# A change to a kernel

A Trainium2 kernel in Tile. Each change is traced through the code before it is run; then its result is given, and at the end why.

## The inputs

From the reference program:

~~~python
D_MODEL = 2048
BATCH = 1
SEQ = 256
DEPTH = 1
HEAD_DIM = 128
DIL_GROUPS = ((128, 1), (512, 4), (2048, 16))
HEADS_PER_DIL_GROUP = 4
N_HEADS_A = HEADS_PER_DIL_GROUP * len(DIL_GROUPS)
N_HEADS_B = 4
WIDTH_A = N_HEADS_A * HEAD_DIM
WIDTH_B = N_HEADS_B * HEAD_DIM
A_OUT = HEADS_PER_DIL_GROUP * HEAD_DIM
D_IN = 3 * WIDTH_A + 3 * WIDTH_B + 2 * D_MODEL
D_FF = 5632
CONV_WIDTH = 3
PLE_DIM = 256
BLOCK = 128
RMS_EPS = 1e-6
ALIBI_MAX = 8.0
N_Q_HEADS = 16
N_KV_HEADS = 2
HEAD_DIM_2 = 64
Q_PER_KV = N_Q_HEADS // N_KV_HEADS
WINDOW = 128
ATTN_WIDTH = N_Q_HEADS * HEAD_DIM_2
KV_WIDTH = N_KV_HEADS * HEAD_DIM_2
SSM_GROUP = 16
SSM_GROUPS = 32
SSM_WIDTH = SSM_GROUP * SSM_GROUPS
SSM_STATE = 64
DT_MIN = 0.001
DT_MAX = 0.1
IN_COLS = ATTN_WIDTH + 2 * KV_WIDTH + SSM_WIDTH + 2 * D_MODEL
NEG_BIG = -1e30
_drawn_inputs = setup_inputs
def setup_inputs(seed=0):
    out = dict(first_inputs(seed))
    for name, value in second_inputs(seed + 1).items():
        if name != "x":
            out[name + "_2"] = value
    return out
def setup_inputs(seed=0):
    import zlib
    import numpy as np
    out = dict(_drawn_inputs(seed))
    spreads = {}
    factors = {'conv_b': 6.741,
     'attn_norm_g_2': 8.0,
     'b_in_2': 8.0,
     'attn_sinks_2': 8.0,
     'ssm_a_re_2': 64.0,
     'ssm_a_im_2': 64.0,
     'ssm_log_dt_2': 64.0,
     'ssm_b_re_2': 64.0,
     'ssm_b_im_2': 64.0,
     'ssm_c_re_2': 64.0,
     'ssm_c_im_2': 64.0,
     'b_glu_2': 8.0,
     'ffn_norm_g_2': 5.733,
     'conv_b_2': 8.0,
     'final_norm_g_2': 7.775}
    for name, (base, spread) in spreads.items():
        noise = np.random.default_rng([zlib.crc32(name.encode()), seed]).standard_normal(out[name].shape)
        drawn = base * np.exp(spread * noise) if base else spread * noise
        out[name] = __import__('jax').numpy.asarray(drawn.astype(out[name].dtype))
    for name, factor in factors.items():
        out[name] = (out[name] * factor).astype(out[name].dtype)
    return out
~~~

## The kernel

This version passes the check below. Parts that the changes do not touch are left out, as marked.

~~~python
import math
from collections import deque
from contextlib import ExitStack
import numpy as np
import concourse.bass as bass
import concourse.tile as tile
from concourse import mybir
F32 = mybir.dt.float32
F32R = mybir.dt.float32r
BF16 = mybir.dt.bfloat16
I32 = mybir.dt.int32
AF = mybir.ActivationFunctionType
OP = mybir.AluOpType
AX = mybir.AxisListType
PSUM = bass.MemoryType.PSUM
D = 2048
DFF = 5632
EPS = 1e-6
BIG = 3e32
NB = DFF // 512
RAW_BUFS = 3
HL_BUFS = 4
LEAD = 3
T4_BUFS = 27
SLOW_BUDGET = 1.7
DEBT = 4.0
WARM = (4, 2, 3)
FIRST_SIZES = [1, 1, 2, 2, 2]
X_PIECES = {0: [0], 2: [1], 3: [2], 4: [3], 5: [4, 5], 6: [6, 7]}
BG_AT_ONCE = 2
def shape_constants():
    i = np.arange(128)
    d = (i[:, None] - i[None, :]).astype(np.float64)
    blocks = []
    for dil in (1, 4, 16):
        diag = np.where((d >= 0) & (d % dil == 0), d, BIG)
        off = d + 128
        off = np.where((off % dil == 0) & ((off <= 128) if dil == 1 else True), off, BIG)
        blocks += [off, diag]
    tri = (i[:, None] >= i[None, :]).astype(np.float64)
    ones = np.ones((128, 128))
    before = np.where(i[:, None] < i[None, :], 0.0, -1e30)
    neg = np.concatenate([before, np.zeros((128, 128)), before], 1)
    diag2 = np.where(d >= 0, d, BIG)
    off2 = np.where(d < 0, d + 128, BIG)
    par = np.zeros((128, 128))
    par[:, 0] = (i // 16) % 2 == 0
    par[:, 1] = (i // 16) % 2 == 1
    return np.concatenate(blocks + [tri, ones, neg, off2, diag2, np.eye(128), par], 1).astype(np.float32)
C_DIST, C_TRI, C_ONES, C_NEG, C_D2, C_ID, C_PAR = 0, 768, 896, 1024, 1408, 1664, 1792
SLOPES_1 = np.exp2(-8.0 * np.arange(1, 13, dtype=np.float32) / np.float32(12)).astype(np.float32)
SLOPES_2 = np.exp2(-8.0 * np.arange(1, 17, dtype=np.float32) / np.float32(16)).astype(np.float32)
def operand(x):
    return x[:, 0], x[:, 1], x
class Unit:
    def __init__(self, chunks, n, evac, pre=None, turned=False, mid=None, tail=0):
        self.mid, self.tail, self.kept = mid, tail, []
        self.chunks, self.n, self.evac, self.pre, self.turned = chunks, n, evac, pre, turned
        self.kh = 1024 // n if turned else 2
        self.banks = n // 128 if turned else 2
    def matmuls(self, nc, ps, ops, hi, lo, first, end, left):
        nk, n = len(ops), self.n
        if left < self.tail:
            self.kept.append((ops, hi, lo, first, end))
            for t in range(2 if end else 0):
                for x in self.kept:
                    self.products(nc, ps, *x, [(k, t) for k in range(len(x[0]))])
                if t == 0:
                    self.mid(ps)
            return
        order = [(k, t) for k in range(nk) for t in range(self.banks)]
        if end:
            order.sort(key=lambda kt: kt[1])
        half = len(order) // 2
        self.products(nc, ps, ops, hi, lo, first, end, order[:half])
        if self.mid and end:
            self.mid(ps)
        self.products(nc, ps, ops, hi, lo, first, end, order[half:])
    def products(self, nc, ps, ops, hi, lo, first, end, order):
        nk, n = len(ops), self.n
        for k, t in order:
            xh, xl, both = ops[k]
            s = slice(t * 128, t * 128 + 128)
            start, stop = first and k == 0, end and k == nk - 1
            if self.turned:
                nc.tensor.matmul(ps[t], hi[:, k, s], both, start=start, stop=False)
                nc.tensor.matmul(ps[t][:, 0:256], lo[:, k, s], xh, start=False, stop=stop)
            else:
                o = ps[t][:, :n]
                nc.tensor.matmul(o, xl[:, s], hi[:, k, :n], start=start, stop=False)
                nc.tensor.matmul(o, xh[:, s], hi[:, k, :n], start=False, stop=False)
                nc.tensor.matmul(o, xh[:, s], lo[:, k, :n], start=False, stop=stop)
class Prog:
    def __init__(self, tc, ctx, ins, out, tap=None):
        self.tc, self.nc, self.ins, self.out = tc, tc.nc, ins, out
        self.tap = tap or (lambda *a: None)
        pool = lambda name, bufs=1, **k: ctx.enter_context(tc.tile_pool(name=name, bufs=bufs, **k))
        self.p_raw = pool("raw", RAW_BUFS)
        self.p_hl = pool("hl", HL_BUFS)
        self.p_t4 = pool("t4", T4_BUFS)
        self.p_b16 = pool("b16", 2)
        self.p_row = pool("row", 2)
        self.p_sm = pool("sm", 4)
        self.p_c = pool("const", 1)
        self.p_acc = pool("acc", 4, space=PSUM)
        self.p_tp = pool("tp", 2, space=PSUM)
        self.p_ms = pool("ms", 2, space=PSUM)
        self.items = []
        self.fg = deque()
        self.bg = deque()
        self.slow = deque()
        self.born = {}
        self.hs = 0
        self.budget = SLOW_BUDGET
# ... lines 115 to 118 left out
    def name(self, s):
        self.n += 1
        return f"{s}_{self.n}"
    def t4(self, shape, dt=F32, name="t"):
        return self.p_t4.tile(shape, dt, name=self.name(name), tag="t4")
    def b16(self, shape, name="b"):
        return self.p_b16.tile(shape, F32, name=self.name(name), tag="b16")
    def sm(self, shape, name="s", dt=F32, bufs=4):
        return self.p_sm.tile(shape, dt, name=self.name(name), tag=f"sm{name}", bufs=bufs)
    def const(self, shape, name, dt=F32):
        return self.p_c.tile(shape, dt, name=name)
    def tp(self, shape):
        return self.p_tp.tile(shape, F32, name=self.name("tp"), tag="tp")
    def ms(self, shape):
        return self.p_ms.tile(shape, F32, name=self.name("ms"), tag="ms")
    def advance(self, q):
        while q:
            try:
                next(q[0])
                return
            except StopIteration:
                q.popleft()
    def job(self, gen):
        self.fg.append(gen)
        self.born[gen] = self.hs
    def charge(self, cost):
        self.budget -= cost
    def stage(self, q, job):
        try:
            self.charge(next(job) or 0)
        except StopIteration:
            q.remove(job)
    def step(self, moved):
        for _ in range(2 if len(self.fg) > 2 else 1):
            if not moved and self.fg and self.born[self.fg[0]] < self.hs:
                self.stage(self.fg, self.fg[0])
        for job in list(self.bg)[:self.at_once]:
            self.stage(self.bg, job)
        while self.slow and self.budget > 0:
            try:
                cost = next(self.slow[0])
            except StopIteration:
                self.slow.popleft()
                continue
            if not cost:
                break
            self.budget -= cost
        self.budget = min(SLOW_BUDGET, max(self.budget, -DEBT) + SLOW_BUDGET)
    def need(self, key):
        while key not in self.XT:
            if self.fg:
                self.advance(self.fg)
            else:
                assert self.bg or self.slow, f"nothing makes {key}"
                self.advance(self.bg or self.slow)
        return self.XT[key]
    def ahead(self, keys):
        moved = False
        for k in keys[self.hs:self.hs + 2]:
            if any(x not in self.XT for x in k):
                self.advance(self.fg)
                moved = True
        return moved
    def wait(self, *keys):
        while any(k not in self.XT for k in keys):
            yield
    def drain(self, q):
        while q:
            self.advance(q)
    def unit(self, w, k0, nk, n0, n, xt, evac, pre=None, sizes=None, turned=False, mid=None, tail=0):
        chunks, c = [], 0
        sizes = list(sizes or [])
        while c < nk:
            m = sizes.pop(0) if sizes else min(2048 // n if turned else 4, nk - c)
            chunks.append((w, k0 + c * 128, m, n0, n, [(xt, c + a) if isinstance(xt, str) else xt[c + a] for a in range(m)]))
            c += m
        self.items.append(Unit(chunks, n, evac, pre, turned, mid, tail))
    def call(self, fn):
        self.items.append(fn)
    def run(self, setup):
# ... lines 199 to 205 left out
        def dma(upto):
            while st["dma"] < min(upto, len(chunks)):
                i = st["dma"]
                w, k0, m, n0, n, _ = chunks[i][2]
                if i in self.pre_dma:
                    self.pre_dma[i]()
                kc = 2 * chunks[i][0].kh
                shape = [128, kc, 2048 // kc]
                raw = self.p_raw.tile(shape, F32, name=f"raw{i}", tag="raw")
                nc.sync.dma_start(raw[:, :m, :n], w[k0:k0 + m * 128, n0:n0 + n].rearrange("(k p) n -> p k n", p=128))
                raws[i] = raw
                st["dma"] += 1
        def split(upto):
            while st["half"] < min(upto, len(halves)):
# ... lines 220 to 224 left out
                hi = self.p_hl.tile([128, kh, 1024 // kh], F32R, name=f"hi{s}", tag="hi")
                lo = self.p_hl.tile([128, kh, 1024 // kh], F32R, name=f"lo{s}", tag="lo")
                raw = raws[ci][:, h:h + e, :n]
                nc.scalar.activation(hi[:, :e, :n], raw, AF.Copy)
                nc.vector.tensor_tensor(lo[:, :e, :n], raw, hi[:, :e, :n].bitcast(F32), op=OP.subtract)
                his[s], los[s] = hi, lo
                st["half"] += 1
                if h + kh >= m:
                    del raws[ci]
        dma(RAW_BUFS)
        for u in self.items:
            if not isinstance(u, Unit):
                u()
                continue
            if u.pre:
                u.pre()
            ps = None
            for i, c in enumerate(u.chunks):
                _, _, m, _, n, xt = c
                for h in range(0, m, u.kh):
                    ops = [self.need(x) for x in xt[h:h + u.kh]]
                    split(self.hs + 1)
                    if ps is None:
                        ps = [self.p_acc.tile([128, 512], F32, name=self.name("acc"), tag="acc")
                              for _ in range(u.banks)]
                    hi, lo = his.pop(self.hs), los.pop(self.hs)
                    end = i == len(u.chunks) - 1 and h + u.kh >= m
                    left = sum(-(-x[2] // u.kh) for x in u.chunks[i:]) - h // u.kh - 1
                    u.matmuls(nc, ps, ops, hi, lo, i == 0 and h == 0, end, left)
                    nxt = self.hs + min(LEAD, self.hs + 1) + 1
                    split(nxt)
                    dma((halves[nxt][0] if nxt < len(halves) else len(chunks)) + RAW_BUFS)
                    self.hs += 1
                    if end:
# ... lines 259 to 263 left out
    def transpose(self, out, in_):
        n = in_.shape[0]
        self.nc.tensor.transpose(out, in_, self.ident[:n, :n])
    def cols(self, specs, ahead=2, wait=3):
        nc = self.nc
        pend = deque()
        for spec in list(specs) + [None] * ahead:
            if spec is not None:
                rows, dst = spec
                r = self.p_row.tile([128, 128], F32, name=self.name("rows"), tag="rows", bufs=3)
# ... lines 274 to 276 left out
                pend.append((r, dst))
            if len(pend) > ahead or (spec is None and pend):
                r, dst = pend.popleft()
                n = dst.shape[1]
# ... lines 281 to 285 left out
    def row_bcast(self, vec):
        r = self.p_row.tile([128, 512], F32, name=self.name("gb"), tag="gb")
        n = vec.shape[-1]
        self.nc.gpsimd.dma_start(r[:, :n], bass.AP(tensor=vec.tensor, offset=vec.offset, ap=[[0, 128], [1, n]]))
        return r
    def split_to(self, dst, src):
        hi, lo = dst
        self.nc.scalar.activation(hi, src, AF.Copy)
        self.nc.vector.tensor_tensor(lo, src, hi.bitcast(F32), op=OP.subtract)
    def xt_job(self, name, kt0, X, gain=None, nk=4):
        nc = self.nc
        for a0 in range(0, nk, 2):
# ... lines 298 to 305 left out
            else:
                for a in range(m):
                    k = kt0 + a0 + a
                    nc.scalar.activation(xt[:, a, 0], ps[:, a], AF.Copy, scale=gain[:, k:k + 1])
                for a in range(m):
                    k = kt0 + a0 + a
# ... lines 312 to 316 left out
    def rstd_begin(self, ss):
        v = self.sm([128, 2], "v")
        self.nc.vector.tensor_reduce(v, ss[:, :, 0:3], axis=AX.X, op=OP.add)
        self.nc.vector.tensor_scalar(v, v, 0.5 / D, 0.5 * EPS, op0=OP.mult, op1=OP.add)
        return v
    def rstd(self, ss, v, name, urgent=True, cols=(0, 1)):
        nc = self.nc
# ... lines 324 to 332 left out
        for it in range(3):
# ... lines 334 to 345 left out
            y = y2
        return out
    def square(self, ss, t, j, x):
        junk = self.p_row.tile([128, 512], BF16, name=self.name("junk"), tag="junk", bufs=1)
        self.nc.scalar.activation(junk[:, :x.shape[-1]], x, AF.Square, accum_out=ss[:, t, j:j + 1])
    def rows(self, r):
        p = self.tp([128, 2, 128])
        for t in range(2):
            self.transpose(p[:, t], r[:, t:t + 1].to_broadcast([128, 128]))
        o = self.p_row.tile([128, 2, 128], F32, name=self.name("R"), tag="gb")
        self.nc.scalar.activation(o, p, AF.Copy)
        return o.rearrange("p t n -> p (t n)")[:, None, :].to_broadcast([128, 2, 256])
    def sum_parts(self, o, ps):
        for a in range(2):
            self.nc.scalar.activation(o[:, a], ps[a][:, 256:512], AF.Copy)
        for a in range(2):
            self.nc.vector.tensor_tensor(o[:, a], o[:, a], ps[a][:, 0:256], op=OP.add)
    def evac_scaled(self, ps, rstd, name):
        o = self.t4([128, 2, 512], name=name)
        for t in range(2):
            self.nc.scalar.activation(o[:, t, :], ps[t], AF.Copy, scale=rstd[:, t:t + 1])
        return o
def first_block(P):
    nc, I = P.nc, P.ins
    w_in = I["w_in"][0]
    S = {}
    C = I["shape_consts"]
    tok = lambda ap: ap.rearrange("(t p) n -> p t n", p=128)
    def setup():
# ... lines 375 to 377 left out
        P.ident = P.const([128, 128], "ident")
        nc.sync.dma_start(P.ident, C[:, C_ID:C_ID + 128])
        def warm_up(n):
            p = P.ms([128, 512])
            for _ in range(n):
                nc.tensor.matmul(p, warm[:, 0, :128], warm[:, 1], start=True, stop=True)
# ... lines 384 to 386 left out
        P.g_mix = P.const([128, 16], "g_mix")
        r = P.p_row.tile([128, 128], F32, name=P.name("rows"), tag="rows", bufs=3)
# ... lines 389 to 394 left out
        def before_first():
            P.advance(P.fg)
            warm_up(WARM[2])
        P.items.insert(0, before_first)
    def load_x(dst, n0, n):
        nc.sync.dma_start(dst[:, :, n0:n0 + n], tok(I["x"][0])[:, :, n0:n0 + n])
    def x_piece(i):
        for j in X_PIECES[i]:
            load_x(S["x"], 256 * j, 256)
    P.pre_dma = {i: (lambda i=i: x_piece(i)) for i in X_PIECES}
# ... lines 405 to 422 left out
    def columns():
        rows = lambda ap: ap.rearrange("o (r c) -> (o r) c", c=128)
        P.g_ffn = P.const([128, 16], "g_ffn")
        P.cw1 = P.const([128, 4, 88], "cw1")
        cw = I["conv_w"][0].rearrange("w (r c) -> w r c", c=128)
        specs = [(rows(I["g_ffn_pre"]), P.g_ffn)] + [(cw[w], P.cw1[:, w]) for w in range(3)]
        specs.append((rows(I["conv_b"]), P.cw1[:, 3]))
        yield from P.cols(specs + second_columns(P))
        nc.vector.tensor_scalar(P.bq, P.bq, 0.125, None, op0=OP.mult)
    def alloc_heads(key, how):
        def go():
            S[key] = how()
        return go
    def rows(q):
        if ("R", q) not in S:
            S["R", q] = P.rows(P.need("rstdq" if q else "rstd"))
        return S["R", q]
    def qk(key, n0, q, sizes=None):
        def evac(ps, i):
            o = S[key][:, 2 * i:2 * i + 2]
            P.sum_parts(o, ps)
            def job():
                nc.vector.tensor_tensor(o, o, rows(q), op=OP.mult)
                if i:
                    P.XT[key] = True
                yield
            P.job(job())
        def both(ps):
            for i in range(2):
                evac(ps[2 * i:2 * i + 2], i)
# ... lines 453 to 457 left out
    def vv(key, n0):
        def evac(ps):
            for t in range(2):
                nc.scalar.activation(S[key][:, t], ps[t], AF.Copy, scale=P.need("rstd")[:, t:t + 1])
            P.XT[key] = True
        P.unit(w_in, 0, 16, n0, 512, "u", evac)
    def heads4(name):
        return P.t4([128, 4, 256], name=name)
    def stick(h):
        yield from P.wait("qb", "kb")
# ... lines 468 to 471 left out
        yb = S["yb", h // 2]
        z = P.ms([128, 384])
        nc.tensor.matmul(z[:, 0:256], k[:, h, 0:128], q[:, h, :], start=True, stop=True)
        nc.tensor.matmul(z[:, 256:384], k[:, h, 128:256], q[:, h, 128:256], start=True, stop=True)
# ... lines 476 to 483 left out
        yield
        r = P.ms([128, 384])
        nc.tensor.matmul(r[:, 0:128], tri, sp[:, 0:128], start=True, stop=True)
        nc.tensor.matmul(r[:, 128:256], tri, sp[:, 128:256], start=True, stop=False)
# ... lines 488 to 494 left out
        v = S["vb"]
        o = P.ms([128, 256])
        hs = slice(h * 128, (h + 1) * 128)
        nc.tensor.matmul(o[:, 0:128], v[:, 0, hs], zm[:, 0:128], start=True, stop=True)
# ... lines 499 to 503 left out
    def start_stick():
        P.bg.extend(stick(h) for h in range(4))
    def dilated(s, qt):
        yield from P.wait(*[f"{c}a{g}" for g in range(3) for c in "qkv"])
        nk = 1 + qt
        n = 3 * nk * 128
        sc = P.t4([128, n], name="sc")
        qs = slice(qt * 128, (qt + 1) * 128)
        parts = [(0, 1, 2)] if qt == 0 else [(0, 1), (2,)]
        for part in parts:
            p = P.ms([128, len(part), nk * 128])
            for i, g in enumerate(part):
                nc.tensor.matmul(p[:, i], S[f"qa{g}"][:, s, qs], S[f"ka{g}"][:, s, 0:nk * 128], start=True, stop=True)
            for i, g in enumerate(part):
                c0 = g * 256
                sl = -float(SLOPES_1[4 * g + s])
                dist = S["cA"][:, c0 + 256 - nk * 128:c0 + 256]
                nc.vector.scalar_tensor_tensor(sc[:, g * nk * 128:(g + 1) * nk * 128], dist, sl, p[:, i],
                                               op0=OP.mult, op1=OP.add)
            yield
        m = P.sm([128, 3], "mx")
        nc.vector.tensor_reduce(m[:, 0:1], sc, axis=AX.X, op=OP.max, negate=True)
        nc.scalar.activation(sc, sc, AF.Exp, bias=m[:, 0:1], accum_out=m[:, 1:2])
        nc.vector.reciprocal(m[:, 2:3], m[:, 1:2])
        nc.vector.tensor_scalar(sc, sc, m[:, 2:3], None, op0=OP.mult)
        yield
        yield
        pt = P.t4([128, n], name="pt")
        for b0 in range(0, 3 * nk, 4):
            b1 = min(3 * nk, b0 + 4)
            p = P.ms([128, 512])
            for b in range(b0, b1):
                P.transpose(p[:, (b - b0) * 128:(b - b0 + 1) * 128], sc[:, b * 128:(b + 1) * 128])
            nc.scalar.activation(pt[:, b0 * 128:b1 * 128], p[:, :(b1 - b0) * 128], AF.Copy)
            yield
        if qt == 0 and s % 2 == 0:
            S["ya", s // 2] = P.t4([128, 2, 2, 256], F32R, "ya")
        ya = S["ya", s // 2][:, s % 2]
        o = P.ms([128, 128])
        for g in range(3):
            for b in range(nk):
                i = g * nk + b
                nc.tensor.matmul(o, S[f"va{g}"][:, b, s * 128:(s + 1) * 128], pt[:, i * 128:(i + 1) * 128],
                                 start=i == 0, stop=i == 3 * nk - 1)
        P.split_to((ya[:, 0, qs], ya[:, 1, qs]), o)
# ... lines 549 to 551 left out
    P.setup = setup
    for key, n0 in (("qb", 4608), ("kb", 5120)):
        P.call(alloc_heads(key, lambda key=key: heads4(key)))
# ... lines 555 to 559 left out
    def alloc_A():
        big = [P.b16([128, 4, 1024], "qkv") for _ in range(2)]
        for i, key in enumerate(A_keys):
            buf = big[i // 4][:, i % 4] if i < 8 else P.t4([128, 1024], name=key)
            S[key] = buf.rearrange("p (h t) -> p h t", h=2 if key[0] == "v" else 4)
# ... lines 565 to 571 left out
    def gate_unit(c, j):
        def evac(ps):
            gates[c, j] = P.evac_scaled(ps, P.need("rstd"), "g" + c)
        P.unit(w_in, 0, 16, 6144 + (2048 if c == "b" else 0) + 512 * j, 512, "u", evac)
    def branch(c, j):
        def pre():
            g = gates[c, j]
            nc.scalar.activation(g, g, AF.Sigmoid)
        def evac(ps):
            g = gates[c, j]
            for t in range(2):
                nc.vector.tensor_tensor(g[:, t], g[:, t], ps[t], op=OP.mult)
            if c == "b":
                ga = gates.pop(("a", j))
                nc.vector.tensor_tensor(ga, ga, g, op=OP.add)
                gates.pop(("b", j))
                P.job(P.xt_job("mix", 4 * j, ga))
# ... lines 589 to 599 left out
    def start_out():
        S["ss1"] = P.const([128, 2, 4], "ss1")
        S["ss2"] = P.const([128, 2, 4], "ss2")
        P.h = P.b16([128, 2, D], "h")
        for j in range(4):
            load_x(P.h, 512 * j, 512)
        pe = P.t4([128, 2, 256], name="p")
        nc.gpsimd.dma_start(pe, tok(I["p"][0, 0]))
        P.job(P.xt_job("p", 0, pe, nk=2))
    def out_unit(j):
        def pre():
            S["gb", j] = P.row_bcast(I["g_mix_post"][0, 512 * j:512 * (j + 1)])
        def evac(ps):
            f = fgs[j] = P.t4([128, 2, 512], name="fg")
            gb = S.pop(("gb", j))
            for t in range(2):
                P.square(S["ss1"], t, j, ps[t])
                if j == 3:
                    nc.scalar.activation(f[:, t], ps[t], AF.Copy)
            if j == 2:
                S["v1"] = P.rstd_begin(S["ss1"])
# ... lines 621 to 628 left out
    def normed(name, rstd, fs, gb, gain):
        def add(i):
            if i < 8:
                f, c = fs(i // 2), slice(256 * (i % 2), 256 * (i % 2) + 256)
                for t in range(2):
                    if i >= 6:
                        nc.vector.tensor_tensor(f[:, t, c], f[:, t, c], gb[:, c], op=OP.mult)
                    hi = P.h[:, t, 256 * i:256 * i + 256]
                    nc.vector.scalar_tensor_tensor(hi, f[:, t, c], rstd[:, t:t + 1], hi, op0=OP.mult, op1=OP.add)
# ... lines 638 to 641 left out
        for j in range(4):
            for i, _ in enumerate(P.xt_job(name, 4 * j, P.h[:, :, j * 512:(j + 1) * 512], gain)):
                add(2 * j + i + 2)
                if i == 1 and gain is not None:
                    for t in range(2):
                        P.square(S["ss2"], t, j, P.h[:, t, j * 512:(j + 1) * 512])
                yield
    def norm_job(gb):
        yield from normed("h", S["rstd1"], lambda j: fgs[j], gb, P.g_ffn)
        fgs.clear()
        P.XT["rstd_f"] = P.rstd(S["ss2"], P.rstd_begin(S["ss2"]), "rstd2", urgent=False)
        yield
    P.e = {}
    def e_unit(j):
        def evac(ps):
            P.e[j] = P.t4([128, 2, 512], name="e")
            for t in range(2):
                nc.scalar.activation(P.e[j][:, t], ps[t], AF.Copy)
            P.charge(9)
        P.unit(I["w_ple_in"][0], 0, 2, 512 * j, 512, "p", evac, mid=(lambda ps: P.advance(P.fg)) if j % 2 else None)
# ... lines 662 to 666 left out
    def start_ffn():
        S["f"] = P.b16([128, 2, D], "f")
    def down(ps, j, first, last):
        f = S["f"][:, :, j * 512:(j + 1) * 512]
        for t in range(2):
            if first:
                nc.scalar.activation(f[:, t], ps[t], AF.Copy)
            else:
                nc.vector.tensor_tensor(f[:, t], f[:, t], ps[t], op=OP.add)
# ... lines 676 to 695 left out
    P.ss_x2 = None
# ... lines 697 to 707 left out
            def job():
                yield from P.xt_job("x2", 4 * j, hj, P.g_attn)
                for t in range(2):
                    P.square(P.ss_x2, t, j, hj[:, t])
                if j == 3:
                    P.XT["rstd_x2"] = P.rstd(P.ss_x2, P.rstd_begin(P.ss_x2), "rstd4", urgent=False)
                yield
# ... lines 715 to 718 left out
def ffn(P, w_up, w_down, xt, rstd, cw, gelu, conv_value, down, last_pre, before_last=None, last_how={}):
    nc = P.nc
    R = {}
    def rows():
        if not R:
            R[0] = P.rows(rstd())
        return R[0]
    def conv(src, dst, f):
        c = cw()
        for a in range(2):
            nc.scalar.activation(dst[:, a], src[:, a], AF.Identity, scale=c[:, 2, f + a:f + a + 1],
                                 bias=c[:, 3, f + a:f + a + 1])
        for a in range(2):
            for w, sh in ((1, 1), (0, 2)):
                nc.vector.scalar_tensor_tensor(dst[:, a, sh:], src[:, a, :256 - sh], c[:, w, f + a:f + a + 1],
                                               dst[:, a, sh:], op0=OP.mult, op1=OP.add)
    def features(ps):
        o = P.t4([128, 2, 2, 256], name="up")
        P.sum_parts(o[:, 0], ps)
        return o
    G = {}
    def gate_evac(b):
        def evac(ps):
            o = features(ps)
            def job():
                src, dst = o[:, 0], o[:, 1]
                nc.vector.tensor_tensor(src, src, rows(), op=OP.mult)
                conv(src, dst, 2 * b)
                yield
                nc.scalar.activation(dst, dst, gelu)
                G[b] = dst
            P.job(job())
        return evac
    def value_evac(b):
        def evac(ps):
# ... lines 754 to 768 left out
            P.job(job())
        return evac
    def ups(b):
        cols = (0, DFF) if conv_value else (DFF, 0)
        if b == 0:
            P.unit(w_up, 0, 16, cols[0], 512, xt, lambda ps: [gate_evac(i)(ps[2 * i:2 * i + 2]) for i in range(2)], turned=True)
        for i in (2 * b, 2 * b + 1):
            if b:
                P.unit(w_up, 0, 16, cols[0] + 256 * i, 256, xt, gate_evac(i), turned=True)
            P.unit(w_up, 0, 16, cols[1] + 256 * i, 256, xt, value_evac(i), turned=True)
    def downs(b0, b1):
        for j in range(4):
            P.unit(w_down, b0 * 512, 4 * (b1 - b0), 512 * j, 512,
                   [(xt + "g", 4 * b0 + k) for k in range(4 * (b1 - b0))],
                   lambda ps, j=j: down(ps, j, b0 == 0, b1 == NB),
                   (lambda j=j: last_pre(j)) if b1 == NB else None,
                   **(last_how if b1 == NB and j == 3 else {}))
    for b in (0, 1, 2, 3):
        ups(b)
# ... lines 788 to 799 left out
def second_columns(P):
    nc, I = P.nc, P.ins
    rows = lambda ap: ap.rearrange("o (r c) -> (o r) c", c=128)
    P.g_attn = P.const([128, 16], "g_attn")
    P.g_ffn2 = P.const([128, 16], "g_ffn2")
    P.cw2 = P.const([128, 4, 44], "cw2")
    P.bq = P.const([128, 8], "bq")
    P.bu = P.const([128, 4], "bu")
    P.bk = P.const([128, 2], "bk")
    P.dskip = P.const([128, 4], "dskip")
# ... lines 810 to 813 left out
    P.sinks = P.const([128, 16], "sinks")
    P.bv = P.const([128, 128], "bv")
    for dst, src in ((P.sinks, I["attn_sinks_2"][0]), (P.bv, b[0, 1152:1280])):
        nc.gpsimd.dma_start(dst, bass.AP(tensor=src.tensor, offset=src.offset, ap=[[0, 128], [1, src.shape[0]]]))
    return [(rows(I["attn_norm_g_2"]), P.g_attn), (rows(I["ffn_norm_g_2"]), P.g_ffn2)] + \
        [(cw[w], P.cw2[:, w]) for w in range(3)] + \
        [(rows(I["conv_b_2"]), P.cw2[:, 3]), (rows(b[:, 0:1024]), P.bq), (rows(b[:, 1280:1792]), P.bu),
         (rows(I["ssm_d_2"]), P.dskip), ((kb, lambda r: r[:2].rearrange("k (d e) -> k d e", d=2)), P.bk)]
def second_block(P):
    nc, I = P.nc, P.ins
    w_in, b_in = I["w_in_2"][0], I["b_in_2"][0]
    S = {}
    C = I["shape_consts"]
    rstd = lambda: P.need("rstd_x2")
    def ssm_params():
        w = P.t4([128, 64, 16], name="ssmw")
        n_used = [0]
        def col():
            n_used[0] += 1
            return w[:, n_used[0] - 1]
        tt = lambda o, a, b, op: nc.gpsimd.tensor_tensor(o, a, b, op=op)
        ts = lambda o, a, s1, s2, o0, o1=OP.bypass: nc.gpsimd.tensor_scalar(o, a, s1, s2, op0=o0, op1=o1)
# ... lines 836 to 841 left out
        L = P.t4([128, 1024], name="Lbc")
# ... lines 843 to 849 left out
        r = P.p_row.tile([128, 128], F32, name=P.name("rows"), tag="rows", bufs=3)
# ... lines 851 to 876 left out
        tab = P.t4([128, 1024], name="tab")
        PW = S["PW"] = tab[:, 0:512].rearrange("p (r i j) -> p r i j", r=2, i=16)
        AR = S["AR"] = tab[:, 512:832].rearrange("p (c l h r i) -> p c l h r i", c=2, l=5, h=2, r=2)
        pw = lambda ri, j0, j1: PW[:, ri, :, j0 - 1:j1]
        ar, ai = PW[:, 0, :, 0], PW[:, 1, :, 0]
        tt(ar, mag, cos, OP.mult)
        tt(ai, mag, sin, OP.mult)
        nr, den, zr, zi = col(), col(), col(), col()
        ts(nr, ar, -1.0, None, OP.add)
        tt(den, a_re, a_re, OP.mult)
        tt(t, a_im, a_im, OP.mult)
        tt(den, den, t, OP.add)
        nc.vector.reciprocal(den, den)
        tt(zr, nr, a_re, OP.mult)
        tt(t, ai, a_im, OP.mult)
        tt(zr, zr, t, OP.add)
        tt(zr, zr, den, OP.mult)
        tt(zi, ai, a_re, OP.mult)
        tt(t, nr, a_im, OP.mult)
        tt(zi, zi, t, OP.subtract)
        tt(zi, zi, den, OP.mult)
        yield
        zb = lambda z: z[:, :, None].to_broadcast([128, 16, 16])
        BP = P.t4([128, 2, 16, 32], name="BP")
        nc.gpsimd.memset(BP, 0.0)
        m = P.t4([128, 4, 16, 16], name="bm")
        tt(m[:, 0], Lb[:, 0], zb(zr), OP.mult)
        tt(m[:, 1], Lb[:, 1], zb(zi), OP.mult)
        tt(m[:, 2], Lb[:, 1], zb(zr), OP.mult)
        tt(m[:, 3], Lb[:, 0], zb(zi), OP.mult)
        yield
        for q in range(2):
            ps = slice(64 * q, 64 * q + 64)
            for ri, op in ((0, OP.subtract), (1, OP.add)):
                tt(BP[ps, ri, :, 16 * q:16 * q + 16], m[ps, 2 * ri], m[ps, 2 * ri + 1], op)
        yield
        yield
        BT = S["BT"] = P.t4([128, 2, 4, 128], name="BT")
        for ri in range(2):
            p = P.ms([128, 512])
            for kt in range(4):
                P.transpose(p[:, kt * 128:(kt + 1) * 128], BP[:, ri, 4 * kt:4 * kt + 4, :].rearrange("p s h -> p (s h)"))
            nc.scalar.activation(BT[:, ri], p, AF.Copy)
            yield
        CP = P.t4([128, 2, 4, 2, 64], name="CP")
        for ri in range(2):
            for q in range(2):
                ts(CP[:, ri, :, q], Lc[:, ri], par[:, q:q + 1], 1.0 - 2.0 * ri, OP.mult, OP.mult)
        CT = S["CT"] = P.t4([128, 2, 4, 128], name="CT")
        yield
        yield
        for ri in range(2):
            p = P.ms([128, 512])
            for kt in range(4):
                P.transpose(p[:, kt * 128:(kt + 1) * 128], CP[:, ri, kt].rearrange("p q e -> p (q e)"))
            nc.scalar.activation(CT[:, ri], p, AF.Copy)
            yield
        def cmul(o, a, b, tmp):
            (orr, oi), (xr, xi), (yr, yi) = o, a, b
            tt(tmp[0], xr, yr, OP.mult)
            tt(tmp[1], xi, yi, OP.mult)
            tt(tmp[2], xr, yi, OP.mult)
            tt(tmp[3], xi, yr, OP.mult)
            tt(orr, tmp[0], tmp[1], OP.subtract)
            tt(oi, tmp[2], tmp[3], OP.add)
        for n in (1, 2, 4, 8):
            tmp = [m[:, i, :, 0:n] for i in range(4)]
            top = [PW[:, ri, :, n - 1:n].to_broadcast([128, 16, n]) for ri in range(2)]
            cmul([pw(ri, n + 1, 2 * n) for ri in range(2)], [pw(ri, 1, n) for ri in range(2)], top, tmp)
            yield
        cur = (PW[:, 0, :, 15], PW[:, 1, :, 15])
        for lev in range(5):
            src = (PW[:, 0, :, 0], PW[:, 1, :, 0]) if lev == 0 else cur
            for hf in range(2):
                s8 = slice(8 * hf, 8 * hf + 8)
                for ri in range(2):
                    nc.gpsimd.tensor_copy(AR[:, 0, lev, hf, ri], src[0][:, s8])
                    ts(AR[:, 1, lev, hf, ri], src[1][:, s8], 1.0 - 2.0 * ri, None, OP.mult)
            if 1 <= lev < 4:
                nxt = (col(), col())
                cmul(nxt, cur, cur, [m[:, i, :, 0] for i in range(4)])
                cur = nxt
            yield
        P.XT["ssm"] = True
        yield
    P.ssm_params = ssm_params
    def ssm():
        yield from P.wait("ssm", "uT")
        uT, BT, CT, PW, AR = S["uT"], S["BT"], S["CT"], S["PW"], S["AR"]
        tt = lambda o, a, b, op: nc.vector.tensor_tensor(o, a, b, op=op)
        y = P.t4([128, 4, 256], name="y")
        for hf in range(2):
            X = P.b16([128, 2, 8, 16, 16], "xs")
            for i in range(8):
                kt, sub = 2 * hf + i // 4, i % 4
                rows = slice(32 * sub, 32 * sub + 32)
                p = P.ms([128, 2, 256])
                for ri in range(2):
                    nc.tensor.matmul(p[:, ri], BT[rows, ri, kt], uT[rows, kt], start=True, stop=True)
                nc.scalar.activation(X[:, :, i].rearrange("p r b j -> p r (b j)"), p, AF.Copy)
                yield
            m = P.t4([128, 1024], name="scan")
            m2 = P.t4([128, 1024], name="scan")
            def level(lev, src, dst):
                n = src.shape[-1]
                A = [AR[:, c, lev, hf, :, :, None].to_broadcast([128, 2, 8, n]) for c in range(2)]
                v = [z[:, :16 * n].rearrange("p (r i b) -> p r i b", r=2, i=8) for z in (m, m2)]
                tt(v[0], A[0], src, OP.mult)
                tt(v[1], A[1], src, OP.mult)
                yield 0.7
                tt(dst, dst, v[0], OP.add)
                for ri in range(2):
                    tt(dst[:, ri], dst[:, ri], v[1][:, 1 - ri], OP.add)
            for j in range(1, 16):
                yield from level(0, X[..., j - 1], X[..., j])
                yield 0.9
            for lev in range(1, 5):
                d = 1 << (lev - 1)
                yield from level(lev, X[:, :, :, 0:16 - d, 15], X[:, :, :, d:16, 15])
                yield 0.9
            for i0 in (0, 4):
                sh = [128, 4, 15, 15]
                v = [z[:, :900].rearrange("p (i b j) -> p i b j", i=4, b=15) for z in (m, m2)]
                c = [X[:, ri, i0:i0 + 4, 0:15, 15:16].to_broadcast(sh) for ri in range(2)]
                a = [PW[:, ri, 8 * hf + i0:8 * hf + i0 + 4, None, 0:15].to_broadcast(sh) for ri in range(2)]
                x = [X[:, ri, i0:i0 + 4, 1:16, 0:15] for ri in range(2)]
                for ro, ra, rc, op in ((0, 0, 0, OP.add), (0, 1, 1, OP.subtract), (1, 0, 1, OP.add), (1, 1, 0, OP.add)):
                    z = v[ra]
                    tt(z, a[ra], c[rc], OP.mult)
                    yield 1.0
                    tt(x[ro], x[ro], z, op)
                    yield 1.0
            yield
            yield
            for kt in (2 * hf, 2 * hf + 1):
                p = P.ms([128, 256])
                for sub in range(4):
                    i = 4 * (kt - 2 * hf) + sub
                    o = p[32 * sub:32 * sub + 32]
                    for ri in range(2):
                        nc.tensor.matmul(o, CT[:, ri, kt, 32 * sub:32 * sub + 32],
                                         X[:, ri, i].rearrange("p b j -> p (b j)"), start=ri == 0, stop=ri == 1)
                nc.vector.scalar_tensor_tensor(y[:, kt], uT[:, kt], P.dskip[:, kt:kt + 1], p, op0=OP.mult, op1=OP.add)
                yield
        nc.scalar.activation(y, y, AF.Gelu)
        yield
        for k0 in (0, 2):
            t = P.t4([128, 2, 2, 256], F32R, "ys")
            P.split_to((t[:, :, 0], t[:, :, 1]), y[:, k0:k0 + 2])
            for a in range(2):
                P.XT["ys", k0 + a] = operand(t[:, a])
        yield
    def features(ps, key, dst, scale, bias):
        tk = P.evac_scaled(ps, rstd(), "tk")
        def job():
            for a0 in (0, 2):
                pt = P.tp([128, 2, 256])
                for a in range(2):
                    for t in range(2):
                        P.transpose(pt[:, a, t * 128:(t + 1) * 128], tk[:, t, (a0 + a) * 128:(a0 + a + 1) * 128])
                for a in range(2):
                    k = a0 + a
                    nc.scalar.activation(dst()[:, k], pt[:, a], AF.Identity, scale=scale, bias=bias(k))
                yield
            P.XT[key] = True
        P.job(job())
    def proj(n0, n, evac, pre=None):
        P.unit(w_in, 0, 16, n0, n, "x2", evac, pre)
    def alloc(key, shape):
        def go():
            S[key] = P.t4(shape, name=key)
        P.call(go)
    P.call(lambda: P.slow.append(ssm()))
    alloc("uT", [128, 4, 256])
    proj(1280, 512, lambda ps: features(ps, "uT", lambda: S["uT"], 1.0, lambda k: P.bu[:, k:k + 1]))
    def kv_evac(ps):
        tk = P.t4([128, 2, 2, 2, 64], name="ktok")
        for t in range(2):
            for d in range(2):
                nc.scalar.activation(tk[:, t, :, d], ps[t][:, 0:128].rearrange("p (k e) -> p k e", k=2), AF.Copy,
                                     scale=rstd()[:, t:t + 1])
            nc.vector.scalar_tensor_tensor(S["v"][:, t * 128:(t + 1) * 128], ps[t][:, 128:256], rstd()[:, t:t + 1],
                                           P.bv, op0=OP.mult, op1=OP.add)
        def job():
            pt = P.tp([128, 2, 256])
            for g in range(2):
                for t in range(2):
                    P.transpose(pt[:, g, t * 128:(t + 1) * 128], tk[:, t, g].rearrange("p d e -> p (d e)"))
            for g in range(2):
                nc.scalar.activation(S["kd"][:, g], pt[:, g], AF.Identity, bias=P.bk[:, g:g + 1])
            P.XT["kd"] = True
            yield
        P.job(job())
    def alloc_kv():
        t = P.t4([128, 1024], name="kv")
        S["v"] = t[:, 256:512]
        S["kd"] = t[:, 512:1024].rearrange("p (a n) -> p a n", a=2)
        S["d2"] = t[:, 0:256]
        nc.gpsimd.dma_start(S["d2"], C[:, C_D2:C_D2 + 256])
    P.call(alloc_kv)
    P.call(lambda: setattr(P, "at_once", 1))
    proj(1024, 256, kv_evac)
    def window(g, qt):
        yield from P.wait("kd", f"q{g}")
        nk = 1 + qt
        w = nk * 128
        qs = slice(qt * 128, qt * 128 + 128)
        q, kd, v = S[f"q{g}"], S["kd"], S["v"]
        sc = [P.t4([128, 4, w], name="sc2") for _ in range(2)]
        dist = S["d2"][:, 256 - w:256]
        for turn in range(2):
            p = [P.ms([128, 2, w]) for _ in range(2)]
            for i in range(2):
                for hq in range(2):
                    par = (hq + turn) % 2
                    half = slice(64 * par, 64 * par + 64)
                    nc.tensor.matmul(p[hq][:, i], q[half, 2 * hq + i, qs], kd[half, g, 0:w], start=True, stop=True)
            for i in range(2):
                for hq in range(2):
                    h = 2 * i + (hq + turn) % 2
                    nc.vector.scalar_tensor_tensor(sc[hq][:, h], dist, -float(SLOPES_2[8 * g + 4 * hq + h]), p[hq][:, i],
                                                   op0=OP.mult, op1=OP.add)
            yield 0.66 * nk
        st = P.sm([128, 4, 8], "st", bufs=2)
        sink = P.sinks[:, 8 * g:8 * g + 8]
        m, l, e, r = st[:, 0], st[:, 1], st[:, 2], st[:, 3]
        nc.vector.tensor_reduce(m[:, 0:4], sc[0], axis=AX.X, op=OP.max)
        yield 0.55 * nk
        nc.vector.tensor_reduce(m[:, 4:8], sc[1], axis=AX.X, op=OP.max)
        nc.vector.tensor_tensor(m, m, sink, op=OP.max)
        nc.vector.tensor_tensor(e, sink, m, op=OP.subtract)
        nc.vector.tensor_scalar(m, m, -1.0, None, op0=OP.mult)
        for hq in range(2):
            for h in range(4):
                i = 4 * hq + h
                nc.scalar.activation(sc[hq][:, h], sc[hq][:, h], AF.Exp, bias=m[:, i:i + 1], accum_out=l[:, i:i + 1])
        nc.scalar.activation(e, e, AF.Exp)
        yield 0.5 + 0.55 * nk
        yield
        nc.vector.tensor_tensor(l, l, e, op=OP.add)
        nc.vector.reciprocal(r, l)
        per = 4 // nk
        pt = [P.t4([128, 4, w], name="pt2") for _ in range(2)]
        for i0 in range(0, 4, per):
            for hq in range(2):
                p = P.ms([128, per, w])
                for i in range(per):
                    for b in range(nk):
                        P.transpose(p[:, i, b * 128:(b + 1) * 128], sc[hq][:, i0 + i, b * 128:(b + 1) * 128])
                nc.scalar.activation(pt[hq][:, i0:i0 + per], p, AF.Copy)
            yield
        yield
        ob = [s.rearrange("p a n -> p (a n)")[:, 0:256] for s in sc]
        for hq in range(2):
            o = P.ms([128, 4, 64])
            for i in range(4):
                for b in range(nk):
                    nc.tensor.matmul(o[:, i], pt[hq][:, i, b * 128:(b + 1) * 128],
                                     v[:, b * 128 + 64 * g:b * 128 + 64 * g + 64], start=b == 0, stop=b == nk - 1)
            nc.vector.tensor_tensor(ob[hq].rearrange("p (a e) -> p a e", a=4), o,
                                    r[:, 4 * hq:4 * hq + 4, None].to_broadcast([128, 4, 64]), op=OP.mult)
        yield 0.8
        yield
        for hq in range(2):
            kp = 4 * g + 2 * hq
            if qt == 0:
                S["at", kp] = P.t4([128, 2, 2, 256], F32R, "at")
            at = S["at", kp]
            p = P.ms([128, 2, 128])
            for a in range(2):
                P.transpose(p[:, a], ob[hq][:, a * 128:(a + 1) * 128])
            P.split_to((at[:, :, 0, qs], at[:, :, 1, qs]), p)
            if qt == 1:
                for a in range(2):
                    P.XT["at", kp + a] = operand(at[:, a])
        yield 0.8
    for g in range(2):
        alloc(f"q{g}", [128, 4, 256])
        proj(512 * g, 512, lambda ps, g=g: features(ps, f"q{g}", lambda: S[f"q{g}"], 0.125,
                                                    lambda k: P.bq[:, 4 * g + k:4 * g + k + 1]))
        P.call(lambda g=g: P.bg.extend([window(g, 0), window(g, 1)]))
    gates = {}
    def gate_unit(c, j):
        n0 = {"a": 1792, "s": 3840}[c] + 512 * j
        def pre():
            S["gb", c, j] = P.row_bcast(b_in[n0:n0 + 512])
        def evac(ps):
            gb = S.pop(("gb", c, j))
            o = gates[c, j] = P.t4([128, 2, 512], name="g" + c)
            for t in range(2):
                nc.vector.scalar_tensor_tensor(o[:, t], ps[t], rstd()[:, t:t + 1], gb, op0=OP.mult, op1=OP.add)
            P.charge(1.3)
        proj(n0, 512, evac, pre)
    def branch(c, j):
        def pre():
            g = gates[c, j]
            nc.scalar.activation(g, g, AF.Sigmoid)
        def evac(ps):
            g = gates[c, j]
            for t in range(2):
                nc.vector.tensor_tensor(g[:, t], g[:, t], ps[t], op=OP.mult)
            if c == "s":
                ga = gates.pop(("a", j))
                nc.vector.tensor_tensor(ga, ga, g, op=OP.add)
                gates.pop((c, j))
                P.job(P.xt_job("mg", 4 * j, ga))
        w, nk, xt = {"a": (I["w_branch_attn_2"][0], 8, "at"), "s": (I["w_branch_ssm_2"][0], 4, "sg")}[c]
        P.unit(w, 0, nk, 512 * j, 512, xt, evac, pre)
    def glu_unit(i):
        def evac(ps):
            gb = S["bglu"][:, 512 * i:512 * i + 512]
            o = P.t4([128, 2, 512], name="glu")
            for t in range(2):
                nc.vector.tensor_tensor(o[:, t], ps[t], gb, op=OP.add)
            if i == 0:
                S["glu"] = o
            else:
                nc.scalar.activation(o, o, AF.Sigmoid)
                nc.vector.tensor_tensor(S["glu"], S["glu"], o, op=OP.mult)
                P.job(P.xt_job("sg", 0, S.pop("glu")))
        P.unit(I["w_glu_2"][0], 0, 4, 512 * i, 512, "ys", evac)
    def load_bglu():
        S["bglu"] = P.t4([128, 1024], name="bglu")
        v = I["b_glu_2"][0]
        nc.gpsimd.dma_start(S["bglu"], bass.AP(tensor=v.tensor, offset=v.offset, ap=[[0, 128], [1, 1024]]))
    for c in "as":
        for j in range(4):
            gate_unit(c, j)
    P.call(load_bglu)
    for j in range(4):
        if j == 3:
            glu_unit(0)
            glu_unit(1)
        branch("a", j)
    for j in range(4):
        branch("s", j)
    S["ss"] = None
    def out_unit(j):
        def evac(ps):
            if S["ss"] is None:
                S["ss"] = P.const([128, 2, 4], "ss5")
            hj = P.h[:, :, j * 512:(j + 1) * 512]
            for t in range(2):
                nc.vector.tensor_tensor(hj[:, t], hj[:, t], ps[t], op=OP.add)
            def job():
                yield from P.xt_job("hx", 4 * j, hj, P.g_ffn2)
                for t in range(2):
                    P.square(S["ss"], t, j, hj[:, t])
                if j == 3:
                    P.XT["rstd_hx"] = P.rstd(S["ss"], P.rstd_begin(S["ss"]), "rstd5", urgent=False)
                yield
# ... lines 1228 to 1231 left out
    def down(ps, j, first, last):
        hj = P.h[:, :, j * 512:(j + 1) * 512]
        if first and j == 0:
            S["ss6"] = P.const([128, 2, 4], "ss6")
        if last and j == 3:
            final(ps, 1)
            return
        for t in range(2):
            nc.vector.tensor_tensor(hj[:, t], hj[:, t], ps[t], op=OP.add)
# ... lines 1241 to 1248 left out
    def final(ps, t):
# ... lines 1250 to 1253 left out
        for j in (0, 1, 3, 2):
            hj = h[:, j * 512:(j + 1) * 512]
            if j in (1, 2):
                nc.scalar.activation(hj, hj, AF.Copy, scale=r)
            elif j == 0:
                nc.vector.tensor_scalar(hj, hj, r, None, op0=OP.mult)
            else:
                nc.vector.scalar_tensor_tensor(hj, hj, r, S["gb", "final", 3], op0=OP.mult, op1=OP.mult)
# ... lines 1262 to 1265 left out
def two_pi_parts():
    rest, parts = 2 * math.pi, []
    for bits in (11, 11, 11):
        e = math.floor(math.log2(rest))
        q = 2.0 ** (e - bits + 1)
        p = math.floor(rest / q) * q
        parts.append(p)
        rest -= p
    return parts + [float(np.float32(rest))]
_INS = ['x', 'p', 'g_mix_pre', 'w_in', 'w_branch_a', 'w_branch_b', 'w_out', 'g_mix_post', 'g_ffn_pre', 'w_up',
        'conv_w', 'conv_b', 'w_down', 'g_ffn_post', 'w_ple_in', 'w_ple_gate', 'attn_norm_g_2', 'w_in_2', 'b_in_2',
# ... lines 1277 to 1279 left out
def body(tc, ins, out):
    with ExitStack() as ctx:
        P = Prog(tc, ctx, ins, out)
        ctx.enter_context(tc.manual_schedule())
        first_block(P)
        second_block(P)
        P.run(P.setup)
def kernel(**inputs):
# ... lines 1288 to 1293 left out
    for name, a in data.items():
        arrays[f"in_{name}_dram"] = a
        ins[name] = nc.dram_tensor(f"in_{name}_dram", a.shape, mybir.dt.from_np(a.dtype), kind="ExternalInput").ap()
    out = nc.dram_tensor("out_0_dram", (1, 256, D), F32, kind="ExternalOutput").ap()
    with tile.TileContext(nc) as tc:
        body(tc, ins, out)
    r = _run(nc, [arrays], core_ids=[0])
    return r.results[0]["out_0_dram"]
~~~

## The check

Each version is built for the chip and then run in the instruction-level simulator with its race detector on. The run must end, and the outputs must be finite and agree with the reference within bounds. A version can fail by a data race, a semaphore race, a deadlock, NaN or inf, wrong values, a read of memory that it has not written, or a refusal by the build. The simulator fills memory that was never written with NaN and refuses most reads of bytes that still belong to an earlier tile. Tile gives a tile its slot at its first write; tiles of one tag take their slots in the order in which the code first writes them, while other ready work may be reordered; a deadlock over slots is found when the kernel is built.

## Change 1, to the kernel above

~~~diff
--- before.py
+++ after.py
@@ -18,10 +18,10 @@
 EPS = 1e-6
 BIG = 3e32
 NB = DFF // 512
-RAW_BUFS = 3
+RAW_BUFS = 4
 HL_BUFS = 4
 LEAD = 3
-T4_BUFS = 27
+T4_BUFS = 25
 SLOW_BUDGET = 1.7
 DEBT = 4.0
 WARM = (4, 2, 3)
@@ -964,7 +964,6 @@
         yield from P.wait("ssm", "uT")
         uT, BT, CT, PW, AR = S["uT"], S["BT"], S["CT"], S["PW"], S["AR"]
         tt = lambda o, a, b, op: nc.vector.tensor_tensor(o, a, b, op=op)
-        y = P.t4([128, 4, 256], name="y")
         for hf in range(2):
             X = P.b16([128, 2, 8, 16, 16], "xs")
             for i in range(8):
@@ -1008,6 +1007,8 @@
                     yield 1.0
             yield
             yield
+            if hf == 0:
+                y = P.t4([128, 4, 256], name="y")
             for kt in (2 * hf, 2 * hf + 1):
                 p = P.ms([128, 256])
                 for sub in range(4):
@@ -1082,7 +1083,12 @@
         w = nk * 128
         qs = slice(qt * 128, qt * 128 + 128)
         q, kd, v = S[f"q{g}"], S["kd"], S["v"]
-        sc = [P.t4([128, 4, w], name="sc2") for _ in range(2)]
+        def eight(name):
+            if nk == 2:
+                return [P.t4([128, 4, w], name=name) for _ in range(2)]
+            t = P.t4([128, 8, w], name=name)
+            return [t[:, 0:4], t[:, 4:8]]
+        sc = eight("sc2")
         dist = S["d2"][:, 256 - w:256]
         for turn in range(2):
             p = [P.ms([128, 2, w]) for _ in range(2)]
@@ -1116,7 +1122,7 @@
         nc.vector.tensor_tensor(l, l, e, op=OP.add)
         nc.vector.reciprocal(r, l)
         per = 4 // nk
-        pt = [P.t4([128, 4, w], name="pt2") for _ in range(2)]
+        pt = eight("pt2")
         for i0 in range(0, 4, per):
             for hq in range(2):
                 p = P.ms([128, per, w])
~~~

### Trace

1. Hunks in order.
   - Constants: `RAW_BUFS` goes from 3 to 4 (pool `raw`, prefetch depth in `dma`), and `T4_BUFS` from 27 to 25 (tag `t4`).
   - `ssm`: `y = P.t4(...)` leaves the top of the generator.
   - `ssm`: the same call reappears under `if hf == 0`, just before the loop that fills `y`.
   - `window`: `sc` comes from `eight("sc2")`. With nk = 2 that is two tiles [128,4,256]; with nk = 1 it is one [128,8,128] and two views.
   - `window`: `pt` comes from `eight("pt2")`, same form.

2. Space. A raw tile holds 2048 fp32, 8192 bytes per partition, so one more adds 8192. The largest t4 tiles hold 1024 fp32, 4096 bytes, so two fewer remove 8192. The new [128,8,128] is also 4096 bytes and does not raise the tag's maximum. The net is zero, and no space refusal arises.

3. Raw ring. Does the deeper prefetch hold more than 4 raws? After `split(nxt)`, all halves below nxt are split. The call `dma(halves[nxt][0] + RAW_BUFS)` then reaches chunk c+3 when half nxt is in chunk c, so live chunks are c to c+3, four tiles in four slots. At the start `dma(4)` issues chunks 0 to 3 and `pre_dma` 0, 2, 3, so x piece 2 (key 3) only moves earlier in the code's order. Where `S["x"]` is allocated is in `setup`, partly left out; key 0 already writes it in the first `dma` call, so the extra piece needs nothing new. At the tail `min(upto, len(chunks))` caps it.

4. `y`. Is it bound for hf = 1? It is a generator local, assigned at hf = 0 and kept. Each `y[:, kt]` is written by `scalar_tensor_tensor` for kt 0,1 then 2,3, before the Gelu reads all four. Its slot is taken at that first write in both versions, so the move saves no slot.

5. Views for nk = 1. `t[:, 0:4]` and `t[:, 4:8]` are [128,4,128], elements 0-511 and 512-1023. Exp and transposes index `sc[hq][:, h]` inside them, and the reduce takes `sc[0]` and `sc[1]` whole. `ob` is `s.rearrange("p a n -> p (a n)")[:, 0:256]`: the two free dims merge contiguously, giving elements 0-255 and 512-767. The ob writes follow the last transposes reading sc, and Tile orders them by tile access. `pt[hq][:, 0:4]` receives a full [128,4,128] bank. The values are unchanged.

6. The remaining question is whether 25 t4 slots suffice. The second block's gate phase is counted in code order. One unit with 16 k-tiles and kh = 2 has 8 halves. Call the halves of the q1 unit Q0-Q7 and those of the eight gate units G0-G63. One `step` per half is assumed; its call lies in left-out lines of `run`.

7. Window timing. `P.at_once` is 1. The q0 features job runs in the steps of Q0, Q1, and sets its key in Q2, where window(0,0) runs its first segment. A qt = 0 window takes 11 steps, including the one that ends the generator; qt = 1 takes 12. So window(0,0) is Q2-G4, window(0,1) G5-G16, window(1,0) G17-G27, window(1,1) G28-G39. In the last one sc is written from G28, pt first at G33, and PV reads it at G36; ob, inside sc, is read at G38.

8. SSM timing. Eight zero-cost yields carry the X matmuls from early in the kv unit to about the second half of q0. The scan of hf = 0 costs 15 × 1.6 + 4 × 1.6 + 16 = 46.4. From there eight steps give 13.6. The steps Q2 to G33 give about 68, less about 21.3 charged by windows and 5.2 by four gates. About 55 is available by G33, so the scan ends a few steps before it, and `y` is first written near G30. hf = 1 is then in its X matmuls, which still read BT.

9. Live t4 tiles at G33, in window(1,1):
   - x2 operands, 16 k-tiles in pairs: 8. The allocation in `xt_job` is partly left out; the tag is inferred from the [.,2,2,256] F32R shape used elsewhere. They are needed until gate unit s3.
   - uT, tab (PW and AR), BT, CT: 4.
   - kv tile, because `v` is read by PV: 1. q1 has gone after the second turn.
   - `S["at", kp]` for kp 0, 2, 4, 6, the last two written at G26: 4.
   - sc: 2, since nk = 2 keeps two tiles.
   - pt: 2, same.
   - gates a0-a3, evacuated at G7, G15, G23, G31: 4.
   - y: 1.

   The sum is 26. That fits 27 slots and exceeds 25.

10. Does a timing error rescue it? If the scan is still running, m and m2 replace y: 27, which still fits the old constant and is worse here. If a3 were not yet evacuated, y gives exactly 25. The margin is one tile, and it rests on the step placement.

11. Does the merged window help? It saves one sc and one pt only at qt = 0. At window(1,0), around G23: 8 + 4 + scan 2 + kv 1 + q1 1 + at 2 + sc 1 + pt 1 + gates 3 = 23, which was never the peak. The peak is at qt = 1, where `eight` returns the old pair.

12. Can the missing slot free itself? The pt copy is on ScalarE, whose instructions `tc.manual_schedule()` in `body` keeps in the order written. The later `hi` splits sit behind it on ScalarE, and the `lo` subtract reads `hi`. TensorE can run at most the few halves already split (LEAD 3). x2 is freed only by s3, about 23 halves later; the gates by the branches after that; sc by PV, which needs pt; y and uT by later ssm steps; BT by hf = 1 matmuls whose X copies are ScalarE instructions behind the blocked copy. at and kv also need later work. No release lies ahead of the blocked write.

13. Remaining place: the s2 evacuation at G55. x2 8, gates 7, uT, tab, CT 3 (BT has gone), m and m2 2, y 1, at 4 = 25, exactly full. The ffn peak depends on left-out lines and is not formed.

14. Weighing. Values, views, raw ring and space hold. The slot count in window(1,1) exceeds the new constant by one on the schedule the printed generators give, and the cycle runs through ScalarE's order. The forecast is a slot deadlock, with doubt from the left-out step call and `xt_job`.

Verdict before the run: it deadlocks (chance of passing: 30 in 100).

### Result

The version deadlocked.

~~~text
DeadlockException: Deadlock detected!
Tile gb_754_14181 (needed by I-14182, InstDMACopy from kernel.py::289) is waiting for a slot of tag 'gb' of pool 'row' (bufs=2); all of that tag's slots are held by gb_729_13765, gb_750_13998.
Tile pt2_734_13810 (needed by I-13822, InstActivation from kernel.py::1132) is waiting for a slot of tag 't4' of pool 't4' (bufs=25); all of that tag's slots are held by BT_510_10407, CT_514_10468, at_666_12981, at_668_12987, at_710_13595, at_712_13601, ga_676_13093, ga_689_13311, ga_704_13524, ga_728_13749, kv_622_12251, pt2_733_13809, sc2_717_13662, sc2_718_13663, tab_503_10278, uT_605_12061, x2_581_11579, x2_583_11605, x2_590_11748, x2_592_11774, x2_599_11917, x2_601_11943, x2_609_12087, x2_611_12113, y_714_13607.
Tile raw297_13843 (needed by I-13844, InstDMACopy from kernel.py::215) is waiting for a slot of tag 'raw' of pool 'raw' (bufs=4); all of that tag's slots are held by raw293_13593, raw294_13660, raw295_13725, raw296_13785.
Tile ms_738_13845 (needed by I-13846, InstMatmult from kernel.py::266) is waiting for a slot of tag 'ms' of pool 'ms' (bufs=2); all of that tag's slots are held by ms_736_13817, ms_737_13823.
If the tiles on a line above must be live at the same time, raise bufs= for their tag or give some of them another tag.
  line 1304, in kernel: with tile.TileContext(nc) as tc:
~~~

## Trying a fix

Step 9 found it. `pt2_734` is the 26th live `t4` tile in `window(1,1)`; the 25 holders include `pt2_733`, both `sc2` tiles, four `ga` tiles and `y_714`. The `gb`, `raw` and `ms` lines are likely queued behind it. `pt` can reuse the bytes of `sc`.

~~~diff
--- before.py
+++ after.py
@@ -1123,5 +1123,5 @@
         nc.vector.reciprocal(r, l)
         per = 4 // nk
-        pt = eight("pt2")
+        pt = sc
         for i0 in range(0, 4, per):
             for hq in range(2):
~~~

Each copy overwrites only blocks whose transposes already filled its bank, and `ob` is written after the PV matmuls of its half, so Tile's ordering keeps the values. The count at G33 falls from 26 to 24, with space unchanged. The main risk is the s2 evacuation, counted at exactly 25, and the later phases in left-out lines. The first block's phases were already scheduled with 25 slots, which favours a pass. Chance of passing: 83 in 100.

The patched version passed the check.

The run confirms that reusing `sc` brings the schedule within 25 slots; the s2 count of exactly 25 is not shown by it, and the patched version was not run on a chip. The patch cures the fault for the check by removing live tiles. It gives up the second use of `eight`, but no overlap that the lines show. Writing `y` over `uT` would save one tile more.

## Why change 1 failed

A tile of a shared tag holds its slot from its first write until its last use, so `bufs` has to cover the peak of live tiles, unless a release can come without the waiting write. `T4_BUFS = 27` covered the 26 of `window(1,1)`; 25 does not. `eight` merges only at nk = 1, and moving the `y` call saves nothing, since the slot is taken at the first write anyway.

On a chip. The build stops while the instructions are being ordered, so no program exists and nothing reaches a chip.

The trace in hindsight. Step 9 decided it: its count of 26 holds, kind for kind. Step 8's "`y` is first written near G30" is false: y_714 is numbered between at_712 and sc2_717, hence before window(1,1) starts at G28, about G26 on the trace's own schedule. Step 12's "sc by PV" is false: in the failing version `ob` lies in sc and is read by the later `at` transposes, as step 7 itself has it. Neither alters the count.

The result settles step 10's doubts: the first scan had ended, y was held, and ga_728 shows a3 evacuated. Steps 6 to 9 rested on the left-out `step` call and `xt_job`; the eight x2 holders confirm the latter. The failing build stopped before step 13's place; the patched version got past it, which shows that the slots suffice there, not that the count is exactly 25.

To carry over. When a change lowers `bufs` of a shared tag in exchange for merged or later-allocated tiles, count the live tiles at the peak phase and check that the savings apply there; a later allocation call saves a slot only if it also makes the first write later.
